# A change to a kernel

A Trainium2 kernel in raw Bass. Each change is traced through the code before it is run; then its result is given, and at the end why.

## The inputs

From the reference program:

~~~python
D_MODEL = 1024
BATCH = 1
SEQ = 256
DEPTH = 1
DEC_BATCH = 8
DEC_SEQ = 8
PAST_LEN = 2048
PAGE_SIZE = 128
D_MIX = D_MODEL
CONV_W = D_MIX // 2
CONV_GROUPS = 8
CONV_K = 3
LRU_W = D_MIX - CONV_W
LRU_HEADS = 8
LRU_HEAD_DIM = LRU_W // LRU_HEADS
LRU_CONV_K = 4
LRU_C = 8.0
N_EXPERTS = 32
TOP_K = 4
D_FF = D_MODEL
SWIGLU_LIMIT = 7.0
SWIGLU_ALPHA = 1.702
MOE_BLOCK = 128
LN_EPS = 1e-5
RMS_EPS = 1e-6
DEEPNORM_ALPHA = (2.0 * DEPTH) ** 0.25
DEEPNORM_BETA = (8.0 * DEPTH) ** -0.25
IN_COLS = 3 * CONV_W + 2 * LRU_W
kernel_name = "hybrid_conv_rglru_moe_decoder_step"
~~~

The reference program's inputs, by name, type and shape:

~~~text
x_prompt: float32 [1, 256, 1024]
x_sample: float32 [8, 8, 1024]
state_conv_a: float32 [1, 8, 2, 512]
state_conv_b: float32 [1, 8, 3, 512]
state_lru_h: float32 [1, 8, 512]
w_in: float32 [1, 1024, 2560]
conv_a_w: float32 [1, 3, 512]
conv_b_w: float32 [1, 4, 512]
conv_b_b: float32 [1, 512]
lru_wa: float32 [1, 8, 64, 64]
lru_ba: float32 [1, 512]
lru_wi: float32 [1, 8, 64, 64]
lru_bi: float32 [1, 512]
lru_lambda: float32 [1, 512]
gn_a: float32 [1, 512]
gn_b: float32 [1, 512]
w_out: float32 [1, 1024, 1024]
ln1_g: float32 [1, 1024]
ln1_b: float32 [1, 1024]
router_w: float32 [1, 1024, 32]
router_b: float32 [1, 32]
exp_w_gate: float32 [1, 32, 1024, 1024]
exp_b_gate: float32 [1, 32, 1024]
exp_w_up: float32 [1, 32, 1024, 1024]
exp_b_up: float32 [1, 32, 1024]
exp_w_down: float32 [1, 32, 1024, 1024]
exp_b_down: float32 [1, 32, 1024]
ln2_g: float32 [1, 1024]
ln2_b: float32 [1, 1024]
~~~

## The kernel

This version passes the check below. Parts that the changes do not touch are left out, as marked.

~~~python
import math
from contextlib import ExitStack
import concourse.bass as bass
from concourse import mybir
P = 128
D = 1024
CH = D // P
SEQ = 256
NB, DS = 8, 8
T = SEQ + NB * DS
TILES = [(0, 128), (128, 128), (256, 64)]
CW = 512
CT = CW // P
HIST = 3
SEG = HIST + DS
S0 = HIST + SEQ
FW = S0 + NB * SEG
OW = FW - HIST
NE, TOPK = 32, 4
UT = 64
MAXU = NE + T * TOPK // UT
TABW = MAXU + 1
HALF = D // 2
SLOTW = 4 * D
NSLOT = 6
ALPHA = 2.0 ** 0.25
LIMIT, SWISH = 7.0, 1.702
LN_EPS, RMS_EPS = 1e-5, 1e-6
LRU_C = 8.0
GELU_A, GELU_B = 0.044715, math.sqrt(2.0 / math.pi)
ROW_WA, ROW_WB, ROW_CB, ROW_BA, ROW_BI, ROW_LAM, ROW_GA, ROW_GB = 0, 3, 7, 8, 9, 10, 11, 12
ROW_SA, ROW_SB, ROW_H0, ROWS = 13, 29, 53, 61
OUT_PA, OUT_PB, OUT_PH, OUT_SA, OUT_SB, OUT_SH, OUTS = 0, 2, 5, 6, 22, 46, 54
IN_GROUPS = [(3, 3), (4, 4), (2, 5), (0, 3), (1, 4)]
LRU_BANKS = [(4, 5), (6, 1), (0, 0)]
CONV_BANKS = [(2, 3), (4, 5), (0, 0)]
LOGIT_BANKS = [1, 7, 3]
SUM_BANKS = [(5, 6), (7, 4), (1, 1)]
PRIOR = [0, 0, 0, 3, 2, 2]
def hybrid_layer(nc, a):
    fp32, bf16 = mybir.dt.float32, mybir.dt.bfloat16
    i32, u32 = mybir.dt.int32, mybir.dt.uint32
    ALU, ACT, AX = mybir.AluOpType, mybir.ActivationFunctionType, mybir.AxisListType
    with ExitStack() as ctx:
        def sb(name, shape, dt=fp32):
            return ctx.enter_context(nc.sbuf_tensor(name, shape, dt))
        def sem(name):
            return ctx.enter_context(nc.semaphore(name))
        ring = sb("ring", [P, NSLOT, SLOTW])
        x = sb("x", [P, 3, D])
        xT = sb("xT", [P, CH, T])
        ident = sb("ident", [P, P])
        ones = sb("ones", [P, P])
        ones_bf = sb("ones_bf", [P, P], bf16)
        earlier_bf = sb("earlier_bf", [P, P], bf16)
        four_ident = sb("four_ident", [P, NE])
        half_sel = sb("half_sel", [2, P])
        iota_i = sb("iota_i", [P, P], i32)
        iota_e = sb("iota_e", [P, NE])
        unit_base = sb("unit_base", [P, TABW])
        unit_steps = sb("unit_steps", [P, T // UT - 1])
        iota_s = sb("iota_s", [P, UT])
        part_1 = sb("part_1", [P, 1])
        router_w = sb("router_w", [P, CH, NE])
        router_b = sb("router_b", [P, NE])
        ln_g = sb("ln_g", [P, D])
        ln_b = sb("ln_b", [P, D])
        stats = sb("stats", [P, 3, 12])
        mean_var = sb("mean_var", [P, 3, 2])
        rstd = sb("rstd", [P, 3])
        shift = sb("shift", [P, 3])
        unit_expert = sb("unit_expert", [1, TABW], i32)
        units_through = sb("units_through", [1, NE], i32)
        AREA = 15600
        area = sb("area", [P, AREA])
        at = [0]
        def carve(parts, *dims, dt=fp32):
            n = math.prod(dims)
            v = area[0:parts, at[0]:at[0] + n]
            at[0] += n
            assert at[0] <= AREA, at[0]
            if dt != fp32:
                v = v.bitcast(dt)
            if len(dims) == 2:
                v = v.rearrange("p (a b) -> p a b", b=dims[1])
            elif len(dims) == 3:
                v = v.rearrange("p (a b c) -> p a b c", b=dims[1], c=dims[2])
            return v
        xl_pad = carve(P, CT, FW)
        cv_pad = carve(P, CT, FW)
        xc = carve(P, CT, OW)
        decay = carve(P, CT, OW)
        drive = carve(P, CT, OW)
        mult = carve(P, CT, OW)
        gate_c = carve(P, CT, T)
        gl = carve(P, CT, T)
        tmp = carve(P, CT, OW)
        conv_a = mult
        conv_gained = drive
        plain_a = decay
        params = carve(ROWS, CW)
# ... lines 102 to 109 left out
        mixer_end = at[0]
        mixT = sb("mixT", [P, CH, T])
        at[0] = 0
        total = carve(P, 3, D)
        logit_part = carve(P, 3, P)
        logits = carve(P, 3, NE)
# ... lines 116 to 123 left out
        n_more = carve(P, NE)
        ends = carve(P, NE + 1)
        pos = carve(P, 3, NE)
        place = carve(P, 3, NE)
        gate_of = carve(P, 3, NE)
        member = carve(P, 3, UT)
        gated = carve(P, 3, P)
        spread = carve(P, T)
        picked = carve(P, 3, TOPK * NE)
        ended = carve(P, NE)
        expert_col = carve(P, 1)
        x_rows = carve(P, HALF)
        xTu = carve(P, HALF)
        hTu = carve(P, HALF)
        g_min = carve(P, HALF)
        up_clip = carve(P, HALF)
        sig = carve(P, HALF)
        hid = carve(P, HALF)
        y_rows = carve(P, HALF)
        bias_rows = carve(2, 3, HALF)
        chosen = sb("chosen", [P, 3, NE], bf16)
        bank = [ctx.enter_context(nc.psum_tensor(f"bank{i}", [P, 512], fp32)) for i in range(8)]
        S = {n: sem(n) for n in (
# ... lines 147 to 159 left out
        slot_loaded = [sem(f"slot_loaded{i}") for i in range(NSLOT)]
        x_in, x1_ok, ln2_ok = ([sem(f"{n}{t}") for t in range(3)] for n in ("x_in", "x1_ok", "ln2_ok"))
        half_used = [sem(f"half_used{m}") for m in range(3)]
# ... lines 163 to 168 left out
        def slot_src(s, e):
            m = experts[s // 2]
            rows = m[e, (s % 2) * HALF:(s % 2 + 1) * HALF, :] if isinstance(e, int) else \
                m[bass.ds(e, 1), (s % 2) * HALF:(s % 2 + 1) * HALF, :].rearrange("o k n -> (o k) n")
            return rows.rearrange("(c p) n -> p c n", p=P)
        def slot(s):
            return ring[:, s, :].rearrange("p (c n) -> p c n", n=D)
        def sample_cols(v_, j):
            w_ = v_[:, j, S0:OW]
            return bass.AP(tensor=w_.tensor, offset=w_.offset, ap=[w_.ap[0], (SEG, NB), (1, DS)])
        @block.sync
        def _(sp):
            for t, (t0, n) in enumerate(TILES):
                src = a["x_prompt"][0, t0:t0 + n, :] if t < 2 else a["x_sample"].rearrange("b s d -> (b s) d")
                sp.dma_start(x[0:n, t, :], src).then_inc(x_in[t], 16)
            for i, (g, s) in enumerate(IN_GROUPS[:3]):
                first_col = g * CW
# ... lines 186 to 191 left out
                sp.dma_start(ring[:, s, :].rearrange("p (c n) -> p c n", n=CW)[:, :, first_col - g * CW:CW],
                             w_in_v[:, :, first_col:(g + 1) * CW]).then_inc(slot_loaded[s], 16)
            for s in range(3):
                sp.dma_start(slot(s), slot_src(s, 0)).then_inc(slot_loaded[s], 16)
            for i, (g, s) in enumerate(IN_GROUPS[3:]):
                sp.wait_ge(S["proj_done"], CT * (i + 1))
                sp.dma_start(ring[:, s, :].rearrange("p (c n) -> p c n", n=CW),
                             w_in_v[:, :, g * CW:(g + 1) * CW]).then_inc(slot_loaded[s], 16)
            sp.wait_ge(S["proj_done"], 3 * CT)
            sp.dma_start(slot(5), w_out_v[:, CT:CH, :]).then_inc(slot_loaded[5], 16)
            sp.wait_ge(S["proj_done"], 4 * CT)
            sp.dma_start(slot(3), w_out_v[:, 0:CT, :]).then_inc(slot_loaded[3], 16)
            for s, done, count in ((4, "proj_done", 5 * CT), (5, "lru_psum", 3), (3, "out_psum", 3)):
                sp.wait_ge(S[done], count)
                sp.dma_start(slot(s), slot_src(s, 0)).then_inc(slot_loaded[s], 16)
            for t in range(3):
                sp.wait_ge(x1_ok[t], 1)
# ... lines 209 to 211 left out
            sp.wait_ge(S["tab_ok"], 1)
            def expert_load(e, before):
                used = sp.value_load(units_through[0:1, before], min_val=1, max_val=MAXU)
                for s in range(NSLOT):
                    sp.wait_ge(half_used[s // 2] if s % 2 == 0 else S[product_done[s // 2]], used)
                    sp.dma_start(slot(s), slot_src(s, e)).then_inc(slot_loaded[s], 16)
            expert_load(1, slice(0, 1))
            with sp.Fori(2, NE) as e:
                expert_load(e, bass.ds(e - 1, 1))
            for t in (1, 0, 2):
                t0, n = TILES[t]
                sp.wait_ge(ln2_ok[t], 1)
                dst = a["y_prompt"][0, t0:t0 + n, :] if t < 2 else a["y_sample"].rearrange("b s d -> (b s) d")
                sp.dma_start(dst, total[0:n, t, :]).then_inc(S["out_dma"], 16)
            sp.wait_ge(S["out_dma"], 48)
            sp.wait_ge(S["states_dma"], 96)
        @block.gpsimd
        def _(pool):
            g = nc.gpsimd
            step = [0]
            def settle(ins):
                step[0] += 1
                ins.then_inc(S["pool_step"], 1)
                pool.wait_ge(S["pool_step"], step[0])
# ... lines 236 to 249 left out
            g.tensor_copy(iota_s[:, :], iota_i[:, 0:UT]).then_inc(S["consts_ok"], 1)
            g.tensor_scalar(unit_steps[:, :], iota_i[:, 1:T // UT], UT, None, ALU.mult).then_inc(S["consts_ok"], 1)
            pool.wait_ge(S["consts_ok"], 6)
            settle(g.iota(iota_i[:, 0:TABW], pattern=[[UT, TABW]], base=1, channel_multiplier=0))
# ... lines 254 to 258 left out
            for j in range(CT):
# ... lines 260 to 265 left out
                last.then_inc(S["hist_ok"], 1)
            def put(col, n, src):
                return g.tensor_copy(states[:, :, col:col + n], src)
            def put_samples(j, col, n, src, first_col):
                return g.tensor_copy(
                    states[:, j, col:col + n * NB].rearrange("p (b k) -> p b k", k=n),
                    src.rearrange("p (b s) -> p b s", s=SEG)[:, :, first_col:first_col + n])
# ... lines 273 to 287 left out
            settle(g.tensor_tensor(x[:, 0, :], x[:, 0, :], ln_g[:, :], ALU.mult))
            g.tensor_tensor(x[:, 0, :], x[:, 0, :], ln_b[:, :], ALU.add).then_inc(x1_ok[0], 1)
            def bias_load(e, m, s):
                src = biases[m][e, :].rearrange("(h n) -> h n", h=2) if isinstance(e, int) else \
                    biases[m][bass.ds(e, 1), :].rearrange("o (h n) -> (o h) n", h=2)
                pool.dma_start(bias_rows[:, m, :], src).then_inc(S[s], 16)
            pool.wait_ge(S["states_dma"], 96)
            bias_load(0, 0, "gu_bias_in")
# ... lines 296 to 299 left out
            with pool.Fori(0, n_unit) as u:
                e = pool.value_load(unit_expert[0:1, bass.ds(u + 1, 1)], min_val=0, max_val=NE - 1)
                pool.wait_ge(S["tab_ok"], 1)
                pool.wait_ge(S["gu_bias_used"], u + 1)
                bias_load(e, 0, "gu_bias_in")
                bias_load(e, 1, "gu_bias_in")
                pool.wait_ge(S["tab_ok"], 1)
                pool.wait_ge(S["down_bias_used"], u + 1)
                bias_load(e, 2, "down_bias_in")
            pool.wait_ge(S["gu_bias_in"], n_unit * 32 + 32)
            pool.wait_ge(S["down_bias_in"], n_unit * 16 + 16)
            pool.wait_ge(S["ln2_in"], 32)
            pool.wait_ge(S["ln2_norm"], 1)
            settle(g.tensor_tensor(total[:, 0, :], total[:, 0, :], ln_g[:, :], ALU.mult))
            g.tensor_tensor(total[:, 0, :], total[:, 0, :], ln_b[:, :], ALU.add).then_inc(ln2_ok[0], 1)
        @block.scalar
        def _(act):
            s_ = nc.scalar
            step = [0]
            def settle(ins):
                step[0] += 1
                ins.then_inc(S["act_step"], 1)
                act.wait_ge(S["act_step"], step[0])
# ... lines 323 to 357 left out
            def gate_sigmoids(j):
                act.wait_ge(S["gates_psum"], j + 1)
                s_.activation(decay[:, j, :], bank[4][:, 0:OW], ACT.Sigmoid, bias=chan[:, j, ROW_BA:ROW_BA + 1])
                s_.activation(drive[:, j, :], bank[5][:, 0:OW], ACT.Sigmoid, bias=chan[:, j, ROW_BI:ROW_BI + 1])\
                    .then_inc(S["sig_ok"], 1)
# ... lines 363 to 406 left out
            def x1t(t):
                act.wait_ge(S["x1t_psum"], t + 1)
                if t < 2:
                    for h_ in range(2):
                        last = s_.copy(xT[:, 4 * h_:4 * h_ + 4, t * P:(t + 1) * P],
                                       bank[((2, 3), (4, 5))[t][h_]][:, :].rearrange("p (c n) -> p c n", c=4))
                else:
                    last = s_.copy(xT[:, :, 2 * P:T], bank[0][:, :].rearrange("p (c n) -> p c n", c=CH))
                last.then_inc(S["x1t_act"], 1)
            def logit_parts(t):
                n = TILES[t][1]
                act.wait_ge(S["part_psum"], t + 1)
                s_.copy(logit_part[:, t, 0:n], bank[LOGIT_BANKS[t]][:, 0:n]).then_inc(S["part_ok"], 1)
# ... lines 420 to 437 left out
            for t, (t0, n) in enumerate(TILES):
                act.wait_ge(x1_ok[t], 1)
                s_.mul(total[0:n, t, :], x[0:n, t, :], ALPHA).then_inc(S["scaled_ok"], 1)
            act.wait_ge(S["gathered"], 1)
            s_.copy(x_rows, bank[3][:, :]).then_inc(S["rows_ok"], 1)
            act.wait_ge(S["xu_psum"], 1)
            s_.copy(xTu, bank[3][:, :]).then_inc(S["xu_ok"], 1)
            act.wait_ge(S["tab_ok"], 1)
            n_unit = act.value_load(units_through[0:1, NE - 1:NE], min_val=NE, max_val=MAXU)
            with act.Fori(0, n_unit) as u:
                act.wait_ge(S["gate_free"], u + 2)
                s_.activation(sig, g_min, ACT.Sigmoid, scale=SWISH).then_inc(S["sig_done"], 1)
                act.wait_ge(S["spread_psum"], u + 1)
                s_.copy(spread, bank[5][:, 0:T]).then_inc(S["spread_ok"], 1)
                act.wait_ge(S["gathered"], u + 2)
                s_.copy(x_rows, bank[3][:, :]).then_inc(S["rows_ok"], 1)
                act.wait_ge(S["hu_psum"], u + 1)
                s_.copy(hTu, bank[4][:, :]).then_inc(S["hu_ok"], 1)
                act.wait_ge(S["xu_psum"], u + 2)
                s_.copy(xTu, bank[3][:, :]).then_inc(S["xu_ok"], 1)
                act.wait_ge(S["y_done"], u + 1)
                s_.copy(y_rows, bank[2][:, :]).then_inc(S["y_ok"], 1)
            for t, (t0, n) in enumerate(TILES):
                act.wait_ge(S["ln2_var"], t + 1)
# ... lines 462 to 467 left out
        def _(dve):
            v = nc.vector
            step = [0]
            def settle(ins):
                step[0] += 1
                ins.then_inc(S["dve_step"], 1)
                dve.wait_ge(S["dve_step"], step[0])
# ... lines 475 to 499 left out
            dve.wait_ge(S["lam_exp"], 1)
            v.tensor_scalar(w, q, 1.0, None, ALU.add).then_inc(S["lam_w"], 1)
            dve.wait_ge(S["lam_w"], 1)
            settle(v.tensor_scalar(d, w, -1.0, None, ALU.add))
# ... lines 504 to 513 left out
            v.tensor_scalar(lam8[:, 0, :], res, -LRU_C, None, ALU.mult)
            v.tensor_scalar(lam8[:, 1, :], res, LRU_C, None, ALU.mult).then_inc(S["lam_ok"], 1)
            dve.wait_ge(S["hist_ok"], CT)
            dve.wait_ge(S["pads_ok"], 1)
# ... lines 518 to 535 left out
            def masked_v(j):
                dve.wait_ge(S["proj_done"], 3 * CT + j + 1)
                v.tensor_tensor(cv_pad[:, j, HIST:S0], bank[j][:, 0:SEQ], gate_c[:, j, 0:SEQ], ALU.mult)\
                    .then_inc(S["cv_ok"], 1)
                v.tensor_tensor(cv_pad[:, j, S0:FW].rearrange("p (b s) -> p b s", s=SEG)[:, :, HIST:SEG],
                                bank[j][:, SEQ:T].rearrange("p (b s) -> p b s", s=DS),
                                gate_c[:, j, SEQ:T].rearrange("p (b s) -> p b s", s=DS), ALU.mult)\
                    .then_inc(S["cv_ok"], 1)
            dve.wait_ge(S["ath_ok"], CT)
            settle(v.tensor_tensor(tmp, decay, decay, ALU.mult))
            v.scalar_tensor_tensor(mult, tmp, 1.0, mult, ALU.add, ALU.mult).then_inc(S["one_m"], 1)
            settle(v.tensor_tensor(drive, drive, xc, ALU.mult))
            dve.wait_ge(S["c_ok"], CT)
# ... lines 549 to 557 left out
            v.tensor_tensor_scan(h, decay.rearrange("p c w -> p (c w)"), drive.rearrange("p c w -> p (c w)"),
                                 0.0, ALU.mult, ALU.add).then_inc(S["h_ok"], 1)
            masked_v(1)
            dve.wait_ge(S["h_ok"], 1)
# ... lines 562 to 571 left out
            def conv_a_tile(j):
                dve.wait_ge(S["cv_ok"], 2 * (j + 1))
                settle(v.tensor_scalar(conv_a[:, j, :], cv_pad[:, j, 1:1 + OW], chan[:, j, ROW_WA:ROW_WA + 1],
                                       None, ALU.mult))
                for k in range(1, 3):
                    last = v.scalar_tensor_tensor(conv_a[:, j, :], cv_pad[:, j, 1 + k:1 + k + OW],
                                                  chan[:, j, ROW_WA + k:ROW_WA + k + 1], conv_a[:, j, :],
                                                  ALU.mult, ALU.add)
                    if k == 1:
                        settle(last)
                last.then_inc(S["conv_ok"], 1)
            def gated_a(j):
                dve.wait_ge(S["proj_done"], 4 * CT + j + 1)
                dve.wait_ge(S["gained_ok"], j + 1)
                for dst, conv, s in ((mixT[:, j, :], conv_gained, "bank_dve"), (plain_a[:, j, 0:T], conv_a, "plain_ok")):
                    v.tensor_tensor(dst[:, 0:SEQ], bank[j][:, 0:SEQ], conv[:, j, 0:SEQ], ALU.mult)
                    v.tensor_tensor(dst[:, SEQ:T].rearrange("p (b s) -> p b s", s=DS),
                                    bank[j][:, SEQ:T].rearrange("p (b s) -> p b s", s=DS), sample_cols(conv, j),
                                    ALU.mult).then_inc(S[s], 1)
# ... lines 591 to 594 left out
            def inv_rms_in(col, s):
                for n, c0, c1 in ((P, col, col + 2), (UT, col + 2, col + 3)):
                    last = v.tensor_scalar(rms[0:n, c0:c1], bank[7][0:n, c0:c1], 1.0 / CW, RMS_EPS, ALU.mult, ALU.add)
                settle(last)
                v.reciprocal(rms[:, col:col + 2], rms[:, col:col + 2])
                v.reciprocal(rms[0:UT, col + 2:col + 3], rms[0:UT, col + 2:col + 3]).then_inc(S[s], 1)
# ... lines 601 to 606 left out
            def add_product(t, banks, col, s):
                n = TILES[t][1]
                for h_ in range(2):
                    src = banks[h_][0:n, :] if t < 2 else banks[h_][UT * h_:UT * h_ + UT, :]
                    last = v.scalar_tensor_tensor(x[0:n, t, h_ * 512:(h_ + 1) * 512], src, rms[0:n, col + t:col + t + 1],
                                                  x[0:n, t, h_ * 512:(h_ + 1) * 512], ALU.mult, ALU.add)
                last.then_inc(S[s], 1)
# ... lines 614 to 621 left out
            dve.wait_ge(S["rmsa_ok"], 1)
            def moments(src, t, n, s):
                v.bn_stats(stats[0:n, t, 0:6], src[0:n, t, 0:512])
                settle(v.bn_stats(stats[0:n, t, 6:12], src[0:n, t, 512:1024]))
                settle(v.bn_aggr(mean_var[0:n, t, :], stats[0:n, t, :].rearrange("p (a b) -> p a b", b=6)))
                settle(v.tensor_scalar(rstd[0:n, t:t + 1], mean_var[0:n, t, 1:2], LN_EPS, None, ALU.add))
                v.reciprocal(rstd[0:n, t:t + 1], rstd[0:n, t:t + 1]).then_inc(S[s], 1)
            def offset(t):
                v.scalar_tensor_tensor(shift[:, t:t + 1], mean_var[:, t, 0:1], -1.0, rstd[:, t:t + 1],
                                       ALU.mult, ALU.mult).then_inc(S["shift_ok"], 1)
            def affine(dst, t, n, centred, count, root, s):
                v.scalar_tensor_tensor(dst[0:n, t, :], dst[0:n, t, :], mean_var[0:n, t, 0:1], ln_g[0:n, :],
                                       ALU.subtract, ALU.mult).then_inc(S[centred], 1)
                dve.wait_ge(S[centred], count)
                dve.wait_ge(S[root], t + 1)
                v.scalar_tensor_tensor(dst[0:n, t, :], dst[0:n, t, :], rstd[0:n, t:t + 1], ln_b[0:n, :],
                                       ALU.mult, ALU.add).then_inc(s, 1)
            dve.wait_ge(S["ln1_in"], 32)
            def residual(t):
                n = TILES[t][1]
                dve.wait_ge(S["out_psum"], t + 1)
                dve.wait_ge(S["lru_left"], t + 1)
                add_product(t, [bank[i] for i in CONV_BANKS[t]], 3, "resid_ok")
                dve.wait_ge(S["resid_ok"], t + 1)
                moments(x, t, n, "var_ok")
            def best_experts(t):
                n = TILES[t][1]
                dve.wait_ge(S["logit_psum"], t + 1)
                settle(v.tensor_tensor(logits[0:n, t, :], bank[LOGIT_BANKS[t]][0:n, 0:NE], router_b[0:n, :], ALU.add))
                settle(v.max(top_v[0:n, t, :], logits[0:n, t, :]))
                v.tensor_scalar(gsum[0:n, t:t + 1], top_v[0:n, t, 0:1], -1.0, None, ALU.mult).then_inc(S["top_ok"], 1)
                settle(v.max_index(top_i[0:n, t, :].bitcast(u32), top_v[0:n, t, :], logits[0:n, t, :]))
                settle(v.tensor_copy(top_f[0:n, t, :], top_i[0:n, t, 0:TOPK].bitcast(u32)))
# ... lines 655 to 659 left out
            def normed_gates(t):
                n = TILES[t][1]
                dve.wait_ge(S["exp_ok"], t + 1)
                settle(v.reciprocal(gsum[0:n, 3 + t:4 + t], gsum[0:n, 3 + t:4 + t]))
                settle(v.tensor_scalar(gates[0:n, t, :], gates[0:n, t, :], gsum[0:n, 3 + t:4 + t], None, ALU.mult))
            residual(0)
            dve.wait_ge(S["states_ok"], 1)
            v.memset(ends[:, 0:1], 0.0)
            v.memset(gates[UT:P, 2, :], 0.0)
            v.memset(chosen_f[UT:P, 2, :], 0.0)
            settle(v.memset(onehot[UT:P, 2, :], 0.0))
            dve.wait_ge(S["rstd_ok"], 1)
            offset(0)
            residual(1)
            affine(x, 1, P, "centred_ok", 1, "rstd_ok", x1_ok[1])
            residual(2)
            affine(x, 2, UT, "centred_ok", 2, "rstd_ok", x1_ok[2])
            dve.wait_ge(S["router_in"], 32)
            best_experts(0)
            best_experts(1)
            normed_gates(0)
            best_experts(2)
            dve.wait_ge(S["rank_psum"], 1)
            counts = bank[6][:, 3 * NE:4 * NE]
            settle(v.tensor_tensor(more, counts.unsqueeze(2).to_broadcast([P, NE, T // UT - 1]),
                                   unit_steps[:, :].unsqueeze(1).to_broadcast([P, NE, T // UT - 1]), ALU.is_gt))
            settle(v.reduce_sum(n_more, more, AX.X))
            settle(v.tensor_tensor_scan(ends[:, 1:NE + 1], n_more, ones[:, 0:NE], 0.0, ALU.add, ALU.add))
            v.tensor_copy(units_through[:, :], ends[0:1, 1:NE + 1])
            v.tensor_scalar(ended, ends[:, 1:NE + 1], part_1[:, 0:1], None, ALU.is_lt)
            settle(v.scalar_tensor_tensor(pos, ends[:, 0:NE].unsqueeze(1).to_broadcast([P, 3, NE]), float(UT),
                                          bank[6][:, 0:3 * NE].rearrange("p (t e) -> p t e", e=NE),
                                          ALU.mult, ALU.add))
            v.reduce_sum(expert_col, ended, AX.X).then_inc(S["expert_col_ok"], 1)
            settle(v.scalar_tensor_tensor(place, pos, 1.0, chosen_f, ALU.add, ALU.mult))
            def members(e, u):
                for t in range(3):
                    last = v.tensor_scalar(member[:, t, :], iota_s[:, :], unit_base[:, u], place[:, t, e],
                                           ALU.add, ALU.is_equal)
                last.then_inc(S["member_ok"], 1)
            def gated_members(e):
                for t in range(3):
                    last = v.tensor_scalar(gated[:, t, :].rearrange("p (h s) -> p h s", h=2),
                                           member[:, t, :].unsqueeze(1).to_broadcast([P, 2, UT]),
                                           gate_of[:, t, e], None, ALU.mult)
                last.then_inc(S["gated_ok"], 1)
            members(slice(0, 1), slice(0, 1))
            normed_gates(1)
            normed_gates(2)
            picks = picked.rearrange("p t (k e) -> p t k e", e=NE)
            settle(v.tensor_tensor(picks, onehot.rearrange("p t (k e) -> p t k e", e=NE),
                                   gates.unsqueeze(3).to_broadcast([P, 3, TOPK, NE]), ALU.mult))
            settle(v.reduce_sum(gate_of, picks.rearrange("p t k e -> p t e k"), AX.X))
            dve.wait_ge(S["member_ok"], 1)
            gated_members(slice(0, 1))
            dve.wait_ge(S["expert_psum"], 1)
            v.tensor_scalar(unit_expert[:, :], bank[7][0:1, 0:TABW], float(NE - 1), None, ALU.min)\
                .then_inc(S["tab_ok"], 1)
            dve.wait_ge(S["tab_ok"], 1)
            dve.wait_ge(S["scaled_ok"], 3)
            dve.sem_inc(S["gate_free"], 1)
            dve.sem_inc(S["total_ok"], 1)
            n_unit = dve.value_load(units_through[0:1, NE - 1:NE], min_val=NE, max_val=MAXU)
            with dve.Fori(0, n_unit) as u:
                e = dve.value_load(unit_expert[0:1, bass.ds(u + 1, 1)], min_val=0, max_val=NE - 1)
                dve.wait_ge(S["gate_done"], u + 1)
                v.tensor_scalar(g_min, bank[0][:, :], LIMIT, None, ALU.min).then_inc(S["gate_free"], 1)
                members(bass.ds(e, 1), bass.ds(u + 1, 1))
                dve.wait_ge(S["spread_psum"], u + 1)
                dve.wait_ge(S["member_ok"], u + 2)
                gated_members(bass.ds(e, 1))
                dve.wait_ge(S["sig_done"], u + 1)
                v.tensor_tensor(g_min, g_min, sig, ALU.mult).then_inc(S["glu_ok"], 1)
                dve.wait_ge(S["up_done"], u + 1)
                v.tensor_scalar(up_clip, bank[1][:, :], LIMIT, -LIMIT, ALU.min, ALU.max).then_inc(S["up_free"], 1)
                dve.wait_ge(S["up_free"], u + 1)
                dve.wait_ge(S["glu_ok"], u + 1)
                v.scalar_tensor_tensor(hid, up_clip, 1.0, g_min, ALU.add, ALU.mult).then_inc(S["hid_ok"], 1)
                for t, (t0, n) in enumerate(TILES):
                    dve.wait_ge(S["combined"], u * 3 + t + 1)
                    for h_ in range(2):
                        b = bank[SUM_BANKS[t][h_]]
                        src = b[0:n, :] if t < 2 else b[UT * h_:UT * h_ + UT, :]
                        cols = slice(h_ * HALF, (h_ + 1) * HALF)
                        last = v.tensor_tensor(total[0:n, t, cols], src, total[0:n, t, cols], ALU.add)
                last.then_inc(S["total_ok"], 1)
            dve.wait_ge(S["ln2_in"], 32)
            for t, (t0, n) in enumerate(TILES):
                if t == 0:
                    dve.wait_ge(S["total_ok"], n_unit + 1)
                moments(total, t, n, "ln2_var")
                if t == 0:
                    dve.wait_ge(S["ln2_rstd"], 1)
                    offset(0)
                else:
                    affine(total, t, n, "ln2_centred", t, "ln2_rstd", ln2_ok[t])
        @block.tensor
        def _(pe):
            mm = nc.tensor.matmul
            pe.wait_ge(S["ident_ok"], 1)
            for t, (t0, n) in enumerate(TILES):
                pe.wait_ge(x_in[t], 16)
                for c in range(CH):
                    b, col = (2 * t + c // 4, (c % 4) * P) if t < 2 else (4, c * n)
                    last = nc.tensor.transpose(bank[b][:, col:col + n], x[0:n, t, c * P:(c + 1) * P],
                                               ident[0:n, 0:n])
                last.then_inc(S["xt_psum"], 1)
            pe.wait_ge(S["xt_dve"], 3)
            def by_channel():
                pe.wait_ge(S["params_in"], 16 * 11)
                for j in range(CT):
                    last = nc.tensor.transpose(bank[6][:, j * 64:j * 64 + ROWS], params[:, j * P:(j + 1) * P],
                                               ident[0:ROWS, 0:ROWS])
                last.then_inc(S["chan_psum"], 1)
            def gate_products(j):
                pe.wait_ge(S["xc_ok"], j + 1)
                if j:
                    pe.wait_ge(S["sig_ok"], j)
                mm(bank[4][:, 0:OW], wa_bd[:, j, :], xc[:, j, :], start=True, stop=True)
                mm(bank[5][:, 0:OW], wi_bd[:, j, :], xc[:, j, :], start=True, stop=True)\
                    .then_inc(S["gates_psum"], 1)
            def sum_squares(col, ok, s):
                pe.wait_ge(S[ok], 1)
                for t, (t0, n) in enumerate(TILES):
                    for j in range(CT):
                        last = mm(bank[7][0:n, col + t:col + t + 1], tmp[:, j, t0:t0 + n], ones[:, 0:1],
                                  start=j == 0, stop=j == CT - 1)
                last.then_inc(S[s], 1)
            freed = {1: ("xl_ok", 1), 2: ("gl_ok", 1), 3: ("c_ok", 1), 4: ("cv_ok", 2)}
            seen = [0] * NSLOT
            for gi, (g, s) in enumerate(IN_GROUPS):
                seen[s] += 1
                w = ring[:, s, :].rearrange("p (c n) -> p c n", n=CW)
                for j in range(CT):
                    if gi == 0 and j == 0:
                        pe.wait_ge(S["first_cols"], 16)
                    elif j == (2 if gi == 0 else 0):
                        pe.wait_ge(slot_loaded[s], 16 * seen[s])
                    if gi:
                        name, per = freed[gi]
                        pe.wait_ge(S[name], per * (j + 1))
                    for c in range(CH):
                        last = mm(bank[j][:, 0:T], w[:, c, j * P:(j + 1) * P], xT[:, c, :],
                                  start=c == 0, stop=c == CH - 1)
                    last.then_inc(S["proj_done"], 1)
                    if gi == 0 and j == 0:
                        by_channel()
                    if gi == 2:
                        if j == 0:
                            pe.wait_ge(S["gatew_in"], 64)
                        gate_products(j)
                    if gi == 4 and j == 1:
                        pe.wait_ge(S["consts_ok"], 7)
                        sum_squares(0, "sqb_ok", "rmsb_psum")
            def out_product(t, banks, grp, s):
                t0, n = TILES[t]
                sides = [(h_, c) for h_ in range(2) for c in range(CT)] if t < 2 else \
                    [(h_, c) for c in range(CT) for h_ in range(2)]
                for h_, c in sides:
                    out = bank[banks[h_]][0:n, :] if t < 2 else bank[banks[h_]][UT * h_:UT * h_ + UT, :]
                    last = mm(out, mixT[:, grp * CT + c, t0:t0 + n], slot(s)[:, c, h_ * 512:(h_ + 1) * 512],
                              start=c == 0, stop=c == CT - 1, skip_group_check=t == 2)
                return last
            pe.wait_ge(S["yb_ok"], 1)
            pe.wait_ge(slot_loaded[5], 32)
            pe.wait_ge(S["sig_ok"], CT)
            for t in range(3):
# ... lines 827 to 831 left out
                out_product(t, LRU_BANKS[t], 1, 5).then_inc(S["lru_psum"], 1)
            pe.wait_ge(slot_loaded[3], 48)
            for t in range(3):
                if t:
                    pe.wait_ge(S["lru_left"], (None, 1, 3)[t])
                out_product(t, CONV_BANKS[t], 0, 3).then_inc(S["out_psum"], 1)
                if t == 0:
# ... lines 839 to 846 left out
            def x1t(t):
                t0, n = TILES[t]
                pe.wait_ge(x1_ok[t], 1)
                for c in range(CH):
                    b, col = ((2, 4)[t] + c // 4, (c % 4) * P) if t < 2 else (0, c * n)
                    last = nc.tensor.transpose(bank[b][:, col:col + n], x[0:n, t, c * P:(c + 1) * P],
                                               ident[0:n, 0:n])
                last.then_inc(S["x1t_psum"], 1)
            def router(t):
                t0, n = TILES[t]
                pe.wait_ge(S["x1t_act"], t + 1)
                for c in range(CH):
                    j = c % 4
                    last = mm(bank[LOGIT_BANKS[t]][j * NE:(j + 1) * NE, 0:n], router_w[:, c, :], xT[:, c, t0:t0 + n],
                              start=c < 4, stop=c >= 4, tile_position=(0, j * NE), skip_group_check=True)
                last.then_inc(S["part_psum"], 1)
            def logit_sum(t):
                n = TILES[t][1]
                pe.wait_ge(S["part_ok"], t + 1)
                mm(bank[LOGIT_BANKS[t]][0:n, 0:NE], logit_part[:, t, 0:n], four_ident[:, :], start=True, stop=True)\
                    .then_inc(S["logit_psum"], 1)
            x1t(0)
# ... lines 869 to 877 left out
            pe.wait_ge(S["chosen_ok"], 3)
            for t, (t0, n) in enumerate(TILES):
                for t2 in range(t):
                    mm(bank[6][:, t * NE:(t + 1) * NE], ones_bf[:, :], chosen[:, t2, :],
                       start=t2 == 0, stop=False)
                mm(bank[6][:, t * NE:(t + 1) * NE], earlier_bf[0:n, :], chosen[0:n, t, :],
                   start=t == 0, stop=True)
            for t, (t0, n) in enumerate(TILES):
                last = mm(bank[6][:, 3 * NE:4 * NE], ones_bf[0:n, :], chosen[0:n, t, :],
                          start=t == 0, stop=t == 2)
            last.then_inc(S["rank_psum"], 1)
            def gather():
                for t, (t0, n) in enumerate(TILES):
                    for side in range(2):
                        last = mm(bank[3][side * UT:(side + 1) * UT, :], member[0:n, t, :],
                                  x[0:n, t, side * HALF:(side + 1) * HALF], start=t == 0, stop=t == 2,
                                  skip_group_check=True)
                last.then_inc(S["gathered"], 1)
            def transposed(b, src, s):
                for c in range(4):
                    last = nc.tensor.transpose(bank[b][:, c * P:(c + 1) * P], src[:, c * P:(c + 1) * P], ident[:, :])
                last.then_inc(S[s], 1)
            pe.wait_ge(S["member_ok"], 1)
            gather()
            pe.wait_ge(S["expert_col_ok"], 1)
            mm(bank[7][0:1, 0:TABW], expert_col[0:TABW, :], ident[0:TABW, 0:TABW], start=True, stop=True)\
                .then_inc(S["expert_psum"], 1)
            pe.wait_ge(S["rows_ok"], 1)
            transposed(3, x_rows, "xu_psum")
            pe.wait_ge(S["tab_ok"], 1)
            n_unit = pe.value_load(units_through[0:1, NE - 1:NE], min_val=NE, max_val=MAXU)
            with pe.Fori(0, n_unit) as u:
                e = pe.value_load(unit_expert[0:1, bass.ds(u, 1)], min_val=0, max_val=NE - 1)
                def product(b, m, left, s):
                    for hf in range(2):
                        pe.wait_ge(slot_loaded[2 * m + hf], e * 16 + 16 * (PRIOR[2 * m + hf] + 1))
                        w = slot(2 * m + hf)
                        for c in range(4):
                            lhsT = left[:, c * P + hf * UT:c * P + hf * UT + UT]
                            end = hf == 1 and c == 3
                            for side in range(2):
                                last = mm(bank[b][side * UT:(side + 1) * UT, :], lhsT,
                                          w[:, c, side * HALF:(side + 1) * HALF], start=False, stop=end,
                                          skip_group_check=True)
                        if hf == 0:
                            last.then_inc(half_used[m], 1)
                    last.then_inc(S[s], 1)
                def biased(b, m):
                    return mm(bank[b][:, :], half_sel[:, :], bias_rows[:, m, :], start=True, stop=False,
                              skip_group_check=True)
                pe.wait_ge(S["xu_ok"], u + 1)
                pe.wait_ge(S["gu_bias_in"], u * 32 + 32)
                pe.wait_ge(S["gate_free"], u + 1)
                biased(0, 0)
                product(0, 0, xTu, "gate_done")
                pe.wait_ge(S["total_ok"], u + 1)
                pe.wait_ge(S["gated_ok"], u + 1)
                for t, (t0, n) in enumerate(TILES):
                    last = nc.tensor.transpose(bank[5][:, t0:t0 + n], gated[0:n, t, :], ident[0:n, 0:n])
                last.then_inc(S["spread_psum"], 1)
                biased(1, 1).then_inc(S["gu_bias_used"], 1)
                product(1, 1, xTu, "up_done")
                pe.wait_ge(S["down_bias_in"], u * 16 + 16)
                pe.wait_ge(S["member_ok"], u + 2)
                gather()
                biased(2, 2).then_inc(S["down_bias_used"], 1)
                pe.wait_ge(S["hid_ok"], u + 1)
                transposed(4, hid, "hu_psum")
                pe.wait_ge(S["rows_ok"], u + 2)
                transposed(3, x_rows, "xu_psum")
                pe.wait_ge(S["hu_ok"], u + 1)
                product(2, 2, hTu, "y_done")
                pe.wait_ge(S["spread_ok"], u + 1)
                pe.wait_ge(S["y_ok"], u + 1)
                for t, (t0, n) in enumerate(TILES):
                    for h_ in range(2):
                        b = bank[SUM_BANKS[t][h_]]
                        last = mm(b[0:n, :] if t < 2 else b[UT * h_:UT * h_ + UT, :],
                                  spread[UT * h_:UT * h_ + UT, t0:t0 + n], y_rows[UT * h_:UT * h_ + UT, :],
                                  start=True, stop=True, skip_group_check=True)
                    last.then_inc(S["combined"], 1)
_INS = ["x_prompt", "x_sample", "state_conv_a", "state_conv_b", "state_lru_h", "w_in", "conv_a_w", "conv_b_w",
        "conv_b_b", "lru_wa", "lru_ba", "lru_wi", "lru_bi", "lru_lambda", "gn_a", "gn_b", "w_out", "ln1_g", "ln1_b",
        "router_w", "router_b", "exp_w_gate", "exp_b_gate", "exp_w_up", "exp_b_up", "exp_w_down", "exp_b_down",
        "ln2_g", "ln2_b"]
_OUTS = [("y_prompt", (1, SEQ, D)), ("y_sample", (NB, DS, D)), ("prompt_conv_a", (1, 1, 2, CW)),
         ("prompt_conv_b", (1, 1, 3, CW)), ("prompt_lru_h", (1, 1, CW)), ("sample_conv_a", (1, NB, 2, CW)),
         ("sample_conv_b", (1, NB, 3, CW)), ("sample_lru_h", (1, NB, CW))]
def kernel(**inputs):
    import numpy as np
    import concourse.bacc as bacc
    from concourse.bass_utils import run_bass_kernel_spmd
    nc = bacc.Bacc("TRN2", target_bir_lowering=False, num_devices=1)
    arrays, args = {}, {}
    for name in _INS:
        v = np.ascontiguousarray(inputs[name])
        arrays[f"in_{name}"] = v
        args[name] = nc.dram_tensor(f"in_{name}", v.shape, mybir.dt.from_np(v.dtype), kind="ExternalInput").ap()
    for name, shape in _OUTS:
        args[name] = nc.dram_tensor(f"out_{name}", shape, mybir.dt.float32, kind="ExternalOutput").ap()
    hybrid_layer(nc, args)
    r = run_bass_kernel_spmd(nc, [arrays], core_ids=[0])
    return tuple(r.results[0][f"out_{name}"] for name, _ in _OUTS)
~~~

## The check

Each version is built for the chip and then run in the instruction-level simulator with its race detector on. The run must end, and the outputs must be finite and agree with the reference within bounds. A version can fail by a data race, a semaphore race, a deadlock, NaN or inf, wrong values, a read of memory that it has not written, or a refusal by the build. The simulator fills memory that was never written with NaN and refuses most reads of bytes that still belong to an earlier tile.

## Change 1, to the kernel above

~~~diff
--- before.py
+++ after.py
@@ -36,6 +36,7 @@
 CONV_BANKS = [(2, 3), (4, 5), (0, 0)]
 LOGIT_BANKS = [1, 7, 3]
 SUM_BANKS = [(5, 6), (7, 4), (1, 1)]
+SUM_ORDER = (0, 2, 1)
 PRIOR = [0, 0, 0, 3, 2, 2]
 def hybrid_layer(nc, a):
     fp32, bf16 = mybir.dt.float32, mybir.dt.bfloat16
@@ -71,6 +72,7 @@
         shift = sb("shift", [P, 3])
         unit_expert = sb("unit_expert", [1, TABW], i32)
         units_through = sb("units_through", [1, NE], i32)
+        last_unit = sb("last_unit", [1, 1], i32)
         AREA = 15600
         area = sb("area", [P, AREA])
         at = [0]
@@ -686,6 +688,7 @@
             settle(v.reduce_sum(n_more, more, AX.X))
             settle(v.tensor_tensor_scan(ends[:, 1:NE + 1], n_more, ones[:, 0:NE], 0.0, ALU.add, ALU.add))
             v.tensor_copy(units_through[:, :], ends[0:1, 1:NE + 1])
+            v.tensor_scalar(last_unit[:, :], ends[0:1, NE:NE + 1], -1.0, None, ALU.add)
             v.tensor_scalar(ended, ends[:, 1:NE + 1], part_1[:, 0:1], None, ALU.is_lt)
             settle(v.scalar_tensor_tensor(pos, ends[:, 0:NE].unsqueeze(1).to_broadcast([P, 3, NE]), float(UT),
                                           bank[6][:, 0:3 * NE].rearrange("p (t e) -> p t e", e=NE),
@@ -718,16 +721,22 @@
             dve.wait_ge(S["tab_ok"], 1)
             dve.wait_ge(S["scaled_ok"], 3)
             dve.sem_inc(S["gate_free"], 1)
-            dve.sem_inc(S["total_ok"], 1)
-            n_unit = dve.value_load(units_through[0:1, NE - 1:NE], min_val=NE, max_val=MAXU)
-            with dve.Fori(0, n_unit) as u:
-                e = dve.value_load(unit_expert[0:1, bass.ds(u + 1, 1)], min_val=0, max_val=NE - 1)
+            n_last = dve.value_load(last_unit[0:1, 0:1], min_val=NE - 1, max_val=MAXU - 1)
+            def add_results(u):
+                for i, t in enumerate(SUM_ORDER):
+                    n = TILES[t][1]
+                    dve.wait_ge(S["combined"], u * 3 + (i + 1))
+                    for h_ in range(2):
+                        b = bank[SUM_BANKS[t][h_]]
+                        src = b[0:n, :] if t < 2 else b[UT * h_:UT * h_ + UT, :]
+                        cols = slice(h_ * HALF, (h_ + 1) * HALF)
+                        last = v.tensor_tensor(total[0:n, t, cols], src, total[0:n, t, cols], ALU.add)
+                    last.then_inc(S["total_ok"], 1)
+            def unit(u, next_expert, next_unit):
                 dve.wait_ge(S["gate_done"], u + 1)
                 v.tensor_scalar(g_min, bank[0][:, :], LIMIT, None, ALU.min).then_inc(S["gate_free"], 1)
-                members(bass.ds(e, 1), bass.ds(u + 1, 1))
-                dve.wait_ge(S["spread_psum"], u + 1)
-                dve.wait_ge(S["member_ok"], u + 2)
-                gated_members(bass.ds(e, 1))
+                dve.wait_ge(S["gated_ok"], u + 1)
+                members(next_expert, next_unit)
                 dve.wait_ge(S["sig_done"], u + 1)
                 v.tensor_tensor(g_min, g_min, sig, ALU.mult).then_inc(S["glu_ok"], 1)
                 dve.wait_ge(S["up_done"], u + 1)
@@ -735,18 +744,20 @@
                 dve.wait_ge(S["up_free"], u + 1)
                 dve.wait_ge(S["glu_ok"], u + 1)
                 v.scalar_tensor_tensor(hid, up_clip, 1.0, g_min, ALU.add, ALU.mult).then_inc(S["hid_ok"], 1)
-                for t, (t0, n) in enumerate(TILES):
-                    dve.wait_ge(S["combined"], u * 3 + t + 1)
-                    for h_ in range(2):
-                        b = bank[SUM_BANKS[t][h_]]
-                        src = b[0:n, :] if t < 2 else b[UT * h_:UT * h_ + UT, :]
-                        cols = slice(h_ * HALF, (h_ + 1) * HALF)
-                        last = v.tensor_tensor(total[0:n, t, cols], src, total[0:n, t, cols], ALU.add)
-                last.then_inc(S["total_ok"], 1)
+                dve.wait_ge(S["spread_psum"], u + 1)
+                dve.wait_ge(S["member_ok"], u + 2)
+                gated_members(next_expert)
+            second = dve.value_load(unit_expert[0:1, 1:2], min_val=0, max_val=NE - 1)
+            unit(0, bass.ds(second, 1), slice(1, 2))
+            with dve.Fori(0, n_last) as before:
+                e = dve.value_load(unit_expert[0:1, bass.ds(before + 2, 1)], min_val=0, max_val=NE - 1)
+                add_results(before)
+                unit(before + 1, bass.ds(e, 1), bass.ds(before + 2, 1))
+            add_results(n_last)
             dve.wait_ge(S["ln2_in"], 32)
             for t, (t0, n) in enumerate(TILES):
                 if t == 0:
-                    dve.wait_ge(S["total_ok"], n_unit + 1)
+                    dve.wait_ge(S["total_ok"], n_last * 3 + 3)
                 moments(total, t, n, "ln2_var")
                 if t == 0:
                     dve.wait_ge(S["ln2_rstd"], 1)
@@ -905,57 +916,68 @@
             pe.wait_ge(S["rows_ok"], 1)
             transposed(3, x_rows, "xu_psum")
             pe.wait_ge(S["tab_ok"], 1)
-            n_unit = pe.value_load(units_through[0:1, NE - 1:NE], min_val=NE, max_val=MAXU)
-            with pe.Fori(0, n_unit) as u:
-                e = pe.value_load(unit_expert[0:1, bass.ds(u, 1)], min_val=0, max_val=NE - 1)
-                def product(b, m, left, s):
-                    for hf in range(2):
-                        pe.wait_ge(slot_loaded[2 * m + hf], e * 16 + 16 * (PRIOR[2 * m + hf] + 1))
-                        w = slot(2 * m + hf)
-                        for c in range(4):
-                            lhsT = left[:, c * P + hf * UT:c * P + hf * UT + UT]
-                            end = hf == 1 and c == 3
-                            for side in range(2):
-                                last = mm(bank[b][side * UT:(side + 1) * UT, :], lhsT,
-                                          w[:, c, side * HALF:(side + 1) * HALF], start=False, stop=end,
-                                          skip_group_check=True)
-                        if hf == 0:
-                            last.then_inc(half_used[m], 1)
-                    last.then_inc(S[s], 1)
-                def biased(b, m):
-                    return mm(bank[b][:, :], half_sel[:, :], bias_rows[:, m, :], start=True, stop=False,
-                              skip_group_check=True)
+            n_last = pe.value_load(last_unit[0:1, 0:1], min_val=NE - 1, max_val=MAXU - 1)
+            def product(b, m, left, s, e, between=None):
+                for hf in range(2):
+                    pe.wait_ge(slot_loaded[2 * m + hf], e * 16 + 16 * (PRIOR[2 * m + hf] + 1))
+                    w = slot(2 * m + hf)
+                    for c in range(4):
+                        lhsT = left[:, c * P + hf * UT:c * P + hf * UT + UT]
+                        end = hf == 1 and c == 3
+                        for side in range(2):
+                            last = mm(bank[b][side * UT:(side + 1) * UT, :], lhsT,
+                                      w[:, c, side * HALF:(side + 1) * HALF], start=False, stop=end,
+                                      skip_group_check=True)
+                    if hf == 0:
+                        last.then_inc(half_used[m], 1)
+                        if between:
+                            between()
+                last.then_inc(S[s], 1)
+            def biased(b, m):
+                return mm(bank[b][:, :], half_sel[:, :], bias_rows[:, m, :], start=True, stop=False,
+                          skip_group_check=True)
+            def combine(u):
+                pe.wait_ge(S["spread_ok"], u + 1)
+                pe.wait_ge(S["y_ok"], u + 1)
+                for t in SUM_ORDER:
+                    t0, n = TILES[t]
+                    for h_ in range(2):
+                        b = bank[SUM_BANKS[t][h_]]
+                        last = mm(b[0:n, :] if t < 2 else b[UT * h_:UT * h_ + UT, :],
+                                  spread[UT * h_:UT * h_ + UT, t0:t0 + n], y_rows[UT * h_:UT * h_ + UT, :],
+                                  start=True, stop=True, skip_group_check=True)
+                    last.then_inc(S["combined"], 1)
+            def unit(u, e, before=None):
                 pe.wait_ge(S["xu_ok"], u + 1)
                 pe.wait_ge(S["gu_bias_in"], u * 32 + 32)
                 pe.wait_ge(S["gate_free"], u + 1)
                 biased(0, 0)
-                product(0, 0, xTu, "gate_done")
-                pe.wait_ge(S["total_ok"], u + 1)
+                product(0, 0, xTu, "gate_done", e, between=None if before is None else lambda: combine(before))
+                if before is not None:
+                    pe.wait_ge(S["total_ok"], before * 3 + 2)
+                biased(1, 1).then_inc(S["gu_bias_used"], 1)
+                product(1, 1, xTu, "up_done", e)
+                if before is not None:
+                    pe.wait_ge(S["total_ok"], before * 3 + 3)
                 pe.wait_ge(S["gated_ok"], u + 1)
                 for t, (t0, n) in enumerate(TILES):
                     last = nc.tensor.transpose(bank[5][:, t0:t0 + n], gated[0:n, t, :], ident[0:n, 0:n])
                 last.then_inc(S["spread_psum"], 1)
-                biased(1, 1).then_inc(S["gu_bias_used"], 1)
-                product(1, 1, xTu, "up_done")
-                pe.wait_ge(S["down_bias_in"], u * 16 + 16)
                 pe.wait_ge(S["member_ok"], u + 2)
                 gather()
+                pe.wait_ge(S["down_bias_in"], u * 16 + 16)
                 biased(2, 2).then_inc(S["down_bias_used"], 1)
                 pe.wait_ge(S["hid_ok"], u + 1)
                 transposed(4, hid, "hu_psum")
                 pe.wait_ge(S["rows_ok"], u + 2)
                 transposed(3, x_rows, "xu_psum")
                 pe.wait_ge(S["hu_ok"], u + 1)
-                product(2, 2, hTu, "y_done")
-                pe.wait_ge(S["spread_ok"], u + 1)
-                pe.wait_ge(S["y_ok"], u + 1)
-                for t, (t0, n) in enumerate(TILES):
-                    for h_ in range(2):
-                        b = bank[SUM_BANKS[t][h_]]
-                        last = mm(b[0:n, :] if t < 2 else b[UT * h_:UT * h_ + UT, :],
-                                  spread[UT * h_:UT * h_ + UT, t0:t0 + n], y_rows[UT * h_:UT * h_ + UT, :],
-                                  start=True, stop=True, skip_group_check=True)
-                    last.then_inc(S["combined"], 1)
+                product(2, 2, hTu, "y_done", e)
+            unit(0, 0)
+            with pe.Fori(0, n_last) as before:
+                e = pe.value_load(unit_expert[0:1, bass.ds(before + 1, 1)], min_val=0, max_val=NE - 1)
+                unit(before + 1, e, before)
+            combine(n_last)
 _INS = ["x_prompt", "x_sample", "state_conv_a", "state_conv_b", "state_lru_h", "w_in", "conv_a_w", "conv_b_w",
         "conv_b_b", "lru_wa", "lru_ba", "lru_wi", "lru_bi", "lru_lambda", "gn_a", "gn_b", "w_out", "ln1_g", "ln1_b",
         "router_w", "router_b", "exp_w_gate", "exp_b_gate", "exp_w_up", "exp_b_up", "exp_w_down", "exp_b_down",
~~~

### Trace

1. Hunks in order.
 - `SUM_ORDER = (0, 2, 1)` is new.
 - `last_unit` is a new SBUF tensor [1,1] i32, written by a DVE `tensor_scalar` from `ends`.
 - DVE loop: the initial `total_ok` increment goes. Unit 0 is peeled, adds move to the next trip, `total_ok` rises by 3 per unit, and `gated_members` moves after `hid`. A `gated_ok` wait is added before `members`.
 - DVE tail: the wait becomes `n_last * 3 + 3`.
 - PE loop: unit 0 is peeled. `combine(before)` sits between the halves of the gate product. The up product moves before the spread transposes.

2. `last_unit`: who writes it before its reads? `ends[:, 1:NE+1]` is settled by its scan, so `ends[0:1, NE:NE+1]` is complete. The write comes before `tab_ok` on DVE, a strict FIFO, with later settled instructions between. PE and DVE both pass `wait_ge(S["tab_ok"], 1)` before `value_load(last_unit...)`. A float result into an i32 output is also what `unit_expert` gets, and the operands are SBUF. The scan adds 1 plus `n_more` per expert, so the count is 32 to 52 and `n_last` is 31 to 51, matching the load bounds. Printed SBUF tensors total about 206,844 bytes against about 212,800; the tensor adds 4 bytes, or one small pad, leaving about 6 KiB.

3. Indices. `TABW` is 53. DVE reads `before + 2`, at most 50 + 2 = 52. PE reads `before + 1`, at most 51. `unit_base` has the same width. Unit 0 uses expert 0, which always has at least one unit; `e * 16 + 16 * (PRIOR + 1)` with integer 0 gives 16 for slot 0, and 64 for slot 3. Every unit keeps its expert.

4. `total_ok` counts. Unit u's adds raise it from 3u to 3u+3. PE in unit 1 waits 2 and then 3; in unit 20 it waits 59 and 60; in unit `n_last` it waits `3*n_last - 1` and `3*n_last`. The DVE tail waits `3*n_last + 3`, which `add_results(n_last)` supplies. Only DVE increments it, in order. Does the lost initial increment matter in unit 0? PE still waits `gate_free >= 1`, whose `sem_inc` follows DVE's waits on `tab_ok` and `scaled_ok >= 3`, so old readers of banks 1, 6 and 7 are finished.

5. Does `combined` match the tile order? PE loops over `SUM_ORDER` and increments after both sides: 3u+1 is tile 0 (banks 5, 6), 3u+2 is tile 2 (bank 1, partitions 0-63 and 64-127), 3u+3 is tile 1 (banks 7, 4). DVE waits `u * 3 + (i + 1)` over the same tuple. For u=0: 1, 2, 3; for u=20: 61, 62, 63. They agree.

6. Can `combine(u)` overwrite a bank still being read?
 - Bank 5 holds the spread, read by ACT; `spread_ok >= u+1` closes that.
 - Bank 4 holds `hTu`'s source; `hu_ok >= u+1` was waited before the down product.
 - Bank 1 was read for `up_clip`; `up_free` precedes `hid`, and PE waited `hid_ok >= u+1`.
 - Banks 6 and 7 were read by the adds of u-1; PE waited `total_ok >= 3(u-1)+3` within unit u.
 The open group in bank 0 is untouched, as `first_mm` clears only its own bank's bits, so the second half still accumulates.

7. Can unit u+1 overwrite sums too early? `biased(1, 1)` writes bank 1 after `total_ok >= 3u+2`, meaning tiles 0 and 2 are added. DVE may still be reading 7 and 4, which are different banks. Spread transposes into bank 5 and `transposed(4, hid, ...)` come after `3u+3`. Bank 2 is rewritten by `biased(2, 2)` after `y_ok >= u+1`, waited in `combine(u)`. Bank 3 is rewritten by `gather` after `xu_ok`, waited at the unit's start. Every reuse has an ordering wait.

8. SBUF reuse by ACT. `spread` for u+1 is written after `spread_psum >= u+2`, and those transposes follow `combine(u)` on PE, whose matmuls finish in program order. `y_rows` waits `y_done >= u+2`, later still. `xTu` for the next unit waits `xu_psum`, after the up product that reads it. `hTu` waits `hu_psum`, after the earlier down product.

9. `member` and `gated`. `members` in unit u+1 waits `gate_done >= u+2`, after PE's gather of unit u, and `gated_ok >= u+2`, after DVE's own reads by `gated_members` of unit u. With the moved block, that added wait is what orders the write. `gated_members` waits `spread_psum >= u+1`, so PE has read `gated`, and `member_ok >= u+2`, so its input is complete. Counts: prelude 1 and then u+2 after unit u, for both semaphores, as PE's waits of `gated_ok >= u+1` and `member_ok >= u+2` expect.

10. DVE scratch and `total`. `g_min` in unit u+1 is written after `gate_done >= u+2`, behind PE's `hid_ok >= u+1`, so `hid` has finished reading it. `up_clip` and `hid` follow `up_done`, later still; the `hid` transposes are earlier on PE. `sig` is rewritten only after `gate_free >= u+3`, beyond the `glu_ok` wait. Does `total` have a same-engine stale read between trips? `add_results(u)` waits `combined >= 3u+1`, and PE issued that after waiting `total_ok >= 3u`. For the last call the same wait lies in unit `n_last`. The read is ordered.

11. Is there a cycle of waits? Take the boundary of units u and u+1. ACT ends unit u with `y_ok = u+1`. PE has `xu_ok >= u+2` and `gate_free >= u+2` from unit u, runs half the gate, and combines. DVE adds, then takes `gate_done = u+2`, clips and writes members. ACT makes the sigmoid. PE, after `total_ok`, does up, then spread (its `gated_ok` is u+2, set at the end of DVE's unit u), then gather. DVE needs `sig_done` and `up_done`, neither needing its later `gated_members`, and gives `hid_ok`. ACT's spread and row copies come in PE's order. Then hu, xu and y follow. Unit 0 is the same without combine. The final `combine(n_last)` needs only ACT's last copies, and DVE's last add needs only that.

12. Loads. Pool needs `gu_bias_used` then `down_bias_used` each unit, incremented once in that order; biases are reloaded only after their readers. SP loads slots behind `half_used` and product completions, with increments per unit unchanged; slot 0 is released before the combine, which reads no slot. The trip total on PE is 1 + `n_last`, equal to Pool's and ACT's `n_unit`.

13. Weighing. No fault follows from the printed lines. The riskiest new access is the late add reading banks 7 and 4 while PE runs the next unit's up product; `total_ok >= before * 3 + 3`, ahead of the transposes into 5 and 4, closes it. Next is the rewrite of `member`, closed by `wait_ge(S["gated_ok"], u + 1)`. The left-out semaphore and helper lines carry a small remaining risk. The forecast is a pass.

Verdict before the run: it passes the check (chance of passing: 89 in 100).

### Result

The version passed the check.

## Why change 1 passed

A near version failed with a data race:

~~~text
RaceCondition: Single-core race (core 0)
WRITE(area) without proper synchronization with prior op READ(area) which is DVE instruction #205, but this WRITE is only synchronized with DVE instructions through #204.
Prior Instruction I-878 : DVE TensorScalarPtr out=[dt.float32@area_set+4783:[[15600, 128], [1, 128]]] in=[dt.float32@area_set+4591:[[15600, 128], [0, 2], [1, 64]], dt.float32@area_set:R[DVE_tmp_883][[15600, 128], [1, 1]]] op0=AluOpType.mult reverse0=False op1=AluOpType.bypass reverse1=False apply_transpose=False is_tensor_scalar_addr=False is_scalar_tensor_tensor=False is_tensor_tensor_scan=False negate_second_output=False 
[cut]
~~~

From that version to this one:

~~~diff
--- before.py
+++ after.py
@@ -736,4 +736,5 @@
                 dve.wait_ge(S["gate_done"], u + 1)
                 v.tensor_scalar(g_min, bank[0][:, :], LIMIT, None, ALU.min).then_inc(S["gate_free"], 1)
+                dve.wait_ge(S["gated_ok"], u + 1)
                 members(next_expert, next_unit)
                 dve.wait_ge(S["sig_done"], u + 1)
~~~

The easiest place to break was `member`. The change moves `gated_members(next_expert)` to the end of `unit`, so the next unit's `members(next_expert, next_unit)` rewrites `member` with few DVE waits between. In the old loop, the later waits on `up_free` and `glu_ok`, raised by DVE instructions behind `gated_members`, covered that read. In the new order they come before it. `gate_done` does not help: PE sends it before its own `gated_ok` wait of that unit. `combined` does not cover the read either.

The line `dve.wait_ge(S["gated_ok"], u + 1)` closes this. After unit 0 `gated_ok` is 2, and unit 1 waits for 2.

The near version lacks only that line. Its message names a DVE read with output at 4783 and input at 4591. The difference, 192, is the size of `member` (3 × 64), so this is `gated_members` at tile 0, reading `member`. The writer is cut; it is likely the first `members` write of the next unit.

The deciding rule comes from the message: the checker wants a DVE write synchronized with an earlier DVE read of the same bytes, here by a semaphore wait. The Trainium skill's VectorE page gives the wait rule for same-engine read-after-write, not for this write-after-read. Whether the near version would go wrong on a chip is not run.

The trace in hindsight. The forecast was right. Step 9 decided it: it paired `members` with `gated_ok >= u+2` in unit u+1 and said the added wait orders the write, which the near version's message bears out. Recounted: 206,844 bytes, waits 59 and 60 in unit 20. The range of 32 to 52 units and the top index 52 hold as bounds; the 1280 routed rows give at most 51 units, since `n_more`, for an expert with rows, is one unit less than its rows need. Step 12 rests partly on left-out lines: Pool's `n_unit` and the list `product_done` are not printed. Step 13 ranked the late add first and `member` second; the near run shows only the second to be fatal when its wait is missing. The pass settles, for the checker, the doubts over left-out helpers, the bank reuse and the cycle of waits.

To carry over. When a reader of a buffer is moved to the end of a loop body in raw Bass, recount which semaphore waits now stand between it and the next trip's write on the same engine. Waits that covered it by coming later may now come before it.
